# A change to a kernel

A Trainium2 kernel in raw Bass. Each change is traced through the code before it is run; then its result is given, and at the end why.

## The inputs

From the reference program:

~~~python
D_MODEL = 2048
BATCH = 1
SEQ = 256
DEPTH = 1
MEM_LEN = 256
XA_HEADS = 4
XA_HEAD_DIM = D_MODEL // XA_HEADS
MIX_WIDTH = D_MODEL
POOL_WIDTH = MIX_WIDTH // 2
POOL_WINDOWS = (2, 4, 8, 16)
POOL_GROUP = POOL_WIDTH // len(POOL_WINDOWS)
DN_HEAD_DIM = 128
DN_WIDTH = MIX_WIDTH - POOL_WIDTH
DN_HEADS = DN_WIDTH // DN_HEAD_DIM
DN_CONV = 4
DN_CHUNK = 64
IN_WIDTH = POOL_WIDTH + 4 * DN_WIDTH + 2 * DN_HEADS
D_FF = 256 * ((8 * D_MODEL // 3 + 255) // 256)
FFN_CONV = 3
EPS = 1e-6
HEAD_DIM = 128
MIX_WIDTH_2 = D_MODEL
NSA_HEADS = MIX_WIDTH_2 // 2 // HEAD_DIM
NSA_KV_GROUPS = 2
NSA_HPG = NSA_HEADS // NSA_KV_GROUPS
MOBA_HEADS = MIX_WIDTH_2 // 2 // HEAD_DIM
CMP_LEN = 32
CMP_STRIDE = 16
CMP_HIDDEN = HEAD_DIM
SEL_LEN = 64
SEL_TOPK = 16
WINDOW = 512
MOBA_BLOCK = 256
MOBA_TOPK = 3
D_FF_2 = 4 * D_MODEL
ROPE_THETA = 10000.0
NSA_Q_CHUNK = 64
MOBA_Q_CHUNK = 16
NSA_Q_W = NSA_HEADS * HEAD_DIM
NSA_KV_W = NSA_KV_GROUPS * HEAD_DIM
NSA_GATE_W = 3 * NSA_HEADS
def setup_inputs(seed=0):
    out = dict(first_inputs(seed))
    for name, value in second_inputs(seed + 1).items():
        if name != "x":
            out[name + "_2"] = value
    return out
def setup_inputs(seed=0):
    import zlib
    import numpy as np
    out = dict(_drawn_inputs(seed))
    spreads = {}
    factors = {'mix_norm_g': 3.356,
     'pool_scale': 4.976,
     'dn_norm_g': 6.804,
     'xa_norm_g': 8.0,
     'mem_norm_g': 8.0,
     'ffn_norm_g': 4.615,
     'ffn_conv_b': 8.0,
     'final_norm_g': 2.804,
     'b_ada_2': 3.421,
     'pre_norm_mix_2': 3.849,
     'post_norm_mix_2': 11.135,
     'cmp_k_pos_2': 8.0,
     'cmp_v_pos_2': 19.36,
     'pre_norm_ffn_2': 3.583,
     'post_norm_ffn_2': 12.682}
    for name, (base, spread) in spreads.items():
        noise = np.random.default_rng([zlib.crc32(name.encode()), seed]).standard_normal(out[name].shape)
        drawn = base * np.exp(spread * noise) if base else spread * noise
        out[name] = __import__('jax').numpy.asarray(drawn.astype(out[name].dtype))
    for name, factor in factors.items():
        out[name] = (out[name] * factor).astype(out[name].dtype)
    return out
~~~

## The kernel

This version passes the check below. Parts that the changes do not touch are left out, as marked.

~~~python
import numpy as np
from contextlib import ExitStack, contextmanager
import concourse.bass as bass
from concourse import mybir
F32 = mybir.dt.float32
F32R = mybir.dt.float32r
ALU = mybir.AluOpType
ACT = mybir.ActivationFunctionType
AX = mybir.AxisListType
P = 128
T = 256
NH = T // P
D = 2048
KT = D // P
EPS = 1e-6
# ... lines 16 to 19 left out
IN_W = 5136
# ... lines 21 to 24 left out
NSA_W = 2584
IN2_W = NSA_W + 3 * 1024
W2A = 432
UK = 4
NSLOT = 4
NRING = 4
LEAD = 2
# ... lines 32 to 85 left out
        self.seq = []
# ... lines 87 to 104 left out
        q.unit0, q.sub0, q.ev0, q.ada0 = units, subs, evs, adas
# ... lines 106 to 110 left out
        q.sub1, q.ev1, q.ada1 = subs, evs, adas
    assert adas == 24
    return {q.name: q for q in ph}
def program(nc, A, out):
    PH = plan()
    order = list(PH.values())
    with ExitStack() as ctx:
        sems = {}
        def S(name):
            if name not in sems:
                sems[name] = ctx.enter_context(nc.semaphore(name))
            return sems[name]
        def fixed(name, shape, dt=F32):
            return ctx.enter_context(nc.sbuf_tensor(name, shape, dt))
# ... lines 125 to 131 left out
        hhi = fixed("hhi", [P, KT, T], F32R)
        hlo = fixed("hlo", [P, KT, T], F32R)
# ... lines 134 to 139 left out
        gains = table("gains", KT)
        post_gain = table("post_gain", KT)
        shifts = fixed("shifts", [P, 2, KT])
# ... lines 143 to 153 left out
        fbx = [flat[:, 512 * i:512 * i + 512] for i in range(2)]
# ... lines 155 to 168 left out
        GP = ctx.enter_context(nc.psum_tensor("GP", [P, 4, 512], F32))
        TA = ctx.enter_context(nc.psum_tensor("TA", [P, 1024], F32))
        TB = ctx.enter_context(nc.psum_tensor("TB", [P, 1024], F32))
        norm_banks = [TA[:, 0:512], TA[:, 512:1024], TB[:, 0:512], GP[:, 2, :], GP[:, 3, :]]
# ... lines 173 to 180 stand in the diff
        STAGES |= {n: ("att", {k: (i if k == "go" else g if k in ("o", "hi", "lo") else u)
                               for k in ("go", "qk", "m", "e", "n", "t", "c", "o", "hi", "lo")})
                   for i, (n, u, g) in enumerate((("xatt", 0, 0), ("natt", 2, 8), ("matt", 14, 12)))}
        STAGES |= {n: ("turn", {"t": i, "c": i}) for n, i in (("qx", 0), ("n2", 4), ("m2", 7))}
        def N(stage, what, count=0):
            kind, before = STAGES[stage]
            return S(f"{kind}_{what}"), before[what] + count
        ident = C("ident")
        def rows(ap, n):
            return ap.unsqueeze(1).broadcast_to([ap.shape[0], n, ap.shape[1]])
# ... lines 191 to 200 left out
        ss = sm(2); ms = sm(2); rt = sm(2); rstd = sm(2)
        beta = sm(16); gdec = sm(16); zab = sm(32); za = zab[:, 0:16]; zb = zab[:, 16:32]; zc = sm(16); zd = sm(16); ze = sm(16)
        dtb = table("dtb"); ea = table("ea"); ex = [sm(32), zab]; gates = sm(48)
        s16 = [sm(16), zc]; m16 = [sm(16), zd]; r16 = [sm(16), ze]; i16 = [sm(16), gates[:, 0:16]]
        mx = [sm(4), sm(4)]; nm = [sm(4), sm(4)]; sme = [sm(4), sm(4)]; rc = [sm(4), sm(4)]
        ar = Arena()
        p1 = ar("p1", [P, NH, IN_W])
# ... lines 208 to 217 left out
        ar = Arena(); ar.at = norm_at
        pmat = ar("pmat", [P, 4, NH, T]); wpool = ar("wpool", [P, 4, 2, T])
        mixT = ar("mixT", [P, 2, T]); fpool = ar("fpool", [P, 2, T])
        ar = Arena(); ar.at = norm_at
        cbuf = [ar(f"cbuf{i}", [P, 4, T]) for i in range(3)]; csg = ar("csg", [P, 4, T])
        ar = Arena()
        xn = ar("xn", [P, NH, D])
        memt = ar("memt", [P, NH, D])
        ar = Arena()
        kv = ar("kv", [P, NH, 2 * D]); kTx = ar("kTx", [P, KT, T]); qTx = ar("qTx", [P, KT, T])
        xq = kv[:, :, 0:D]
        xpr = [kv[:, 0, 1024 * i:1024 * i + 1024].rearrange("p (a b) -> p a b", b=T) for i in range(2)]
        xpT = [kv[:, 1, 1024 * i:1024 * i + 1024].rearrange("p (a b c) -> p a b c", b=4, c=P) for i in range(2)]
        ar = Arena(); ar.at = arena0 + 4 * NH * 2 * D
# ... lines 232 to 245 stand in the diff
        scr2 = ar.at
        pr2 = [p2[:, i, 0:1024].rearrange("p (a b) -> p a b", b=T) for i in range(2)]
# ... lines 248 to 250 left out
        ar.at = cmp_at
        posT = ar("posT", [P, 2, 32]); w2c = ar("w2c", [P, 2, P]); hid = ar("hid", [P, 62])
        ar = Arena(); ar.at = scr2
# ... lines 254 to 256 left out
        ar = Arena(); ar.at = scr2 - 16384
        w1c = ar("w1c", [P, 32, P])
        ar = Arena()
        o2 = ar("o2", [P, NH, D]); junk = ar("junk", [P, D]); gpb = [ar("gpb0", [P, D])]; dg = [ar("dg0", [P, 4, P])]
        ar = Arena()
# ... lines 262 to 267 left out
        def loop(eng, n):
            if n == 1:
                yield 0
            else:
                with eng.Fori(0, n) as i:
                    yield i
# ... lines 274 to 281 left out
            def loop(self, i, n, per):
                start = self.n
                self.reg, self.per = i, per if n > 1 else 0
                yield
                assert self.n - start == per, (self.n - start, per)
                self.n, self.reg, self.per = start + n * per, 0, 0
# ... lines 288 to 445 left out
                nc.vector.tensor_scalar(nm[i % 2], mx[i % 2], -u["scale"], None, ALU.mult).then_inc(N(nm_, "m")[0], 1)
# ... lines 447 to 503 left out
        def turn_in2(pe, turn, nm_):
            for g, (_, _, cs) in enumerate(columns2(nm_)):
# ... lines 506 to 508 left out
                elif nm_ == "m2":
                    pe.wait_ge(*N("natt", "lo", 4))
# ... lines 511 to 514 left out
                m.then_inc(N(nm_, "t")[0], 1)
        def turn_in2_act(act, nm_):
# ... lines 517 to 524 stand in the diff
            return (v // 8, v % 8 + 1) if v % 8 >= LEAD else (v // 8 - 1, v % 8 + 9)
        def hooked(table, more={}):
            out = {at: list(fs) for at, fs in more.items()}
            for v_, f in table.items():
                t_, at = spot(v_)
                out.setdefault(at, []).append(lambda it, t_=t_, f=f: f() if it == t_ else None)
            return out
        ar = Arena(); ar.at = arena0 + 4 * NH * D
# ... lines 533 to 535 left out
        def unit_source(q, it, b, u):
# ... lines 537 to 552 left out
            if n.startswith("up2"):
                return wsrc(A["w_up_2"], (2 * it + b) * 512 + 2048 * int(n[3:]), 512, 0, u)
# ... lines 555 to 562 stand in the diff
                        dst = raw[j % NSLOT][:, :, :]
                    elif last_cols and b == 1:
                        src = wsrc(A["w_in_2"], NSA_W - W2A, W2A, 0, u)
                        dst = raw[j % NSLOT][:, :, 0:W2A]
                    else:
# ... lines 568 to 578 stand in the diff
                if q.name == "w_in2a":
                    iteration(q, n, True)
        @block.gpsimd
        def _(g):
            link = Chain(g, S("pool_step"))
            def rope(c0, n, h):
# ... lines 585 to 588 left out
                g.tensor_tensor(rp[1][:, 0:n, :], x2, sn, ALU.mult)
                g.tensor_tensor(rp[2][:, 0:n, :], x1, sn, ALU.mult)
# ... lines 591 to 598 stand in the diff
            g.dma_start(pmat[:, :, :, :].rearrange("p a b c -> p (a b c)"), A["pool_mats"]).then_inc(S("pool_in"), 16)
            g.dma_start(wpool[:, :, :, :], A["w_pool"]).then_inc(S("pool_in"), 16)
# ... lines 601 to 604 left out
            def joined(hf, e, level):
                a = slice(4 * e, 4 * e + 4)
                g.tensor_tensor(DN[hf]["MT"][:, a, :], DN[hf]["LT"][:, a, :], rows(level, 4), ALU.mult).then_inc(S("lv_m"), 1)
# ... lines 608 to 653 left out
            g.dma_start(memt[:, :, :], A["mem"].rearrange("b (h p) d -> p (b h) d", p=P)).then_inc(S("mem_in"), 16)
            for e in range(2):
                g.wait_ge(S(f"evac{e}"), 1 + PH["ffn1b"].ev1)
# ... lines 657 to 663 stand in the diff
                else:
                    for n, (phase, its, parts) in enumerate((("w_in2a", 3, [(KV0, 2)]),
                                                             ("w_in2a", 3, [(KV0 + 512, 2), (KV0 + 1024, 2), (0, 8)]),
                                                             ("w_in2b", 1, [(QM0, 8)]), ("w_in2b", 2, [(QM0 + 1024, 8)]))):
                        for e in range(2):
                            g.wait_ge(S(f"evac{e}"), 1 + PH[phase].ev0 + its)
# ... lines 670 to 680 left out
        def _(pe):
            def turn(dst, src, n=P):
                return pe.transpose(dst, src, ident[0:n, 0:n] if n != P else ident)
            def product(q, ahi, alo, ready, mid=None, end=None, first=None, points={}):
# ... lines 685 to 727 left out
            def norm(nm_):
                for q in range(4):
                    for h in range(NH):
                        g = q * NH + h
                        pe.wait_ge(*N(nm_, "xn", h + 1))
                        if g >= 5:
                            pe.wait_ge(*N(nm_, "f", g - 4))
                        bank = norm_banks[g % 5]
                        for k in range(4):
                            m = turn(bank[:, k * P:(k + 1) * P], xn_of[nm_][:, h, (4 * q + k) * P:(4 * q + k + 1) * P])
                        m.then_inc(N(nm_, "t")[0], 1)
            def raw_turn(s, k):
# ... lines 740 to 762 stand in the diff
            pe.wait_ge(S("pool_in"), 32)
            pe.wait_ge(S("ada_read"), 1 + PH["w_in"].ada1)
# ... lines 765 to 920 left out
            def dn_turn():
                for hf in range(NH):
# ... lines 923 to 925 left out
                    for h in range(8):
                        m = turn(AB[0][hf][:, h, :], DN[hf]["MT"][:, h, :])
# ... lines 928 to 937 stand in the diff
                        pe.wait_ge(S("kx_c"), g - 1)
                    for j in range(2):
# ... lines 940 to 947 stand in the diff
            pe.wait_ge(S("kx_c"), 8)
# ... lines 949 to 955 stand in the diff
                    pe.wait_ge(S("f1_conv"), it + base[1] + 1)
                    for f_ in range(4):
                        for h in range(NH):
                            m = turn(TA[:, f_ * T + h * P:f_ * T + h * P + P], tok[0][:, h, f_ * P:f_ * P + P])
                    m.then_inc(S("f1_tg"), 1)
                return f
            def ffn1_end(base):
                def f(it):
                    pe.wait_ge(S("evac1"), it + base[0] + 2)
                    pe.wait_ge(S("f1_f"), it + base[1] + 1)
                    for f_ in range(4):
                        for h in range(NH):
                            m = turn(TB[:, f_ * T + h * P:f_ * T + h * P + P], tok[1][:, h, f_ * P:f_ * P + P])
# ... lines 969 to 982 stand in the diff
                else:
# ... lines 984 to 996 left out
            def cmp_second(j):
# ... lines 998 to 1002 left out
                else:
                    for g in range(2):
# ... lines 1005 to 1011 stand in the diff
            for e in range(2):
                pe.wait_ge(S(f"evac{e}"), 1 + PH["w_in2c"].ev1)
            pe.wait_ge(S("ada_read"), 1 + PH["w_in2c"].ada1)
# ... lines 1015 to 1020 left out
            pe.wait_ge(*N("natt", "lo", 4))
# ... lines 1022 to 1027 left out
            product(PH["w_ob"], hhi, hlo, lambda u: N("matt", "lo", 4),
                    points={divmod(i + 1, 4): lambda i=i: gate_row(0, i) for i in range(4)})
# ... lines 1030 to 1046 left out
        def _(act):
            def split_hi(q, it, j):
                kind, b, u = q.seq[j]
                if kind == "a":
                    return
                act.wait_ge(S(f"raw_in{j % NSLOT}"), 16 * (it * (len(q.seq) // NSLOT) + q.unit0 // NSLOT + j // NSLOT + 1))
                g = b * q.units + u
                for s in range(2):
                    act.wait_ge(S("mm_done"), it * q.subs + (q.sub0 + 2 * g + s - NRING + 1) + NRING)
                    nc.scalar.copy(whi[(2 * g + s) % NRING][:, :, 0:q.width], raw[j % NSLOT][:, 2 * s:2 * s + 2, 0:q.width])\
                        .then_inc(S("hi_done"), 1)
# ... lines 1058 to 1073 left out
            def phase(q, hooks, peel=False, last={}, ahead=True, head={}):
# ... lines 1075 to 1085 left out
                if not same:
                    both = {at: hooks.get(at, []) + last.get(at, []) for at in hooks.keys() | last.keys()}
# ... lines 1088 to 1111 stand in the diff
                        e = b % 2
                        act.wait_ge(S("mm_done"), block_end(q, it, b) + NRING)
# ... lines 1114 to 1116 left out
                        if scale is not None:
                            act.wait_ge(S("raw_rs"), scale + 1)
                            for h in range(NH):
                                m = nc.scalar.activation(dst[:, h, bass.ds(col, q.width)], GP[:, 2 * e + h, 0:q.width], ACT.Copy,
                                                         scale=scale_of[scale][:, h:h + 1])
# ... lines 1122 to 1126 left out
            def root_mean(nm_, X, ready, dst):
                for h in range(NH):
                    for w in ready[h]:
                        act.wait_ge(*w)
                    nc.scalar.activation(dst(h), X[:, h, :], ACT.Square, accum_out=ss[:, h:h + 1]).then_inc(N(nm_, "ss")[0], 1)
                    act.wait_ge(*N(nm_, "ms", h + 1))
                    nc.scalar.activation(rt[:, h:h + 1], ms[:, h:h + 1], ACT.Sqrt).then_inc(N(nm_, "rt")[0], 1)
            def evacuated(name):
                return [[(S("evac0"), 1 + PH[name].ev1), (S("evac1"), 1 + PH[name].ev1)], []]
            def norm(nm_, X, ready, between=None):
                root_mean(nm_, X, ready, lambda h: xn_of[nm_][:, h, :])
                if between:
                    between()
                for g in range(8):
                    q, h = divmod(g, NH)
# ... lines 1142 to 1151 stand in the diff
            nc.scalar.activation(beta.rearrange("p (a b) -> p a b", b=8), bl, ACT.Sigmoid).then_inc(S("gp_b"), 1)
            act.wait_ge(S("gp_ax"), 1)
            nc.scalar.activation(zc, zb, ACT.Exp, scale=-1.0)
            nc.scalar.activation(ea, ea, ACT.Exp).then_inc(S("gp_e"), 1)
            for i in range(4):
# ... lines 1157 to 1159 left out
                nc.scalar.copy(mixT[:, :, :], v(TA, T)[:, 0:2, :]).then_inc(S("pool_mix"), 1)
# ... lines 1161 to 1224 left out
            def out_upper(hf):
                act.wait_ge(S("dn_yt"), hf + 1)
                nc.scalar.copy(hhi[:, 8:16, hf * P:hf * P + P], AB[0][hf]).then_inc(S("dn_hi"), 1)
# ... lines 1228 to 1234 left out
            out_upper(0)
# ... lines 1236 to 1261 stand in the diff
                    act.wait_ge(S("f1_tg"), it + fb0 + 1)
                    act.wait_ge(S("f1_lo"), it + fb0 + 1)
                    for f in range(4):
                        c = 16 * (it + fb0) + 4 * f
                        m = nc.scalar.activation(ft[:, f, :], v(TA, T)[:, f, :], ACT.Identity,
                                                 scale=ffn_w[:, bass.ds(c + 2, 1)], bias=ffn_w[:, bass.ds(c + 3, 1)])
                    m.then_inc(S("f1_a"), 1)
                    act.wait_ge(S("f1_conv"), it + fb0 + 2)
                    nc.scalar.activation(fsg[:, :, :], ft[:, :, :], ACT.Sigmoid).then_inc(S("f1_s"), 1)
                def up(it):
# ... lines 1272 to 1285 stand in the diff
                    act.wait_ge(S(f"evac{e}"), 1 + PH["w_in2a"].ev1)
                nc.scalar.activation(gates.rearrange("p (a b) -> p a b", b=24), p2[:, :, NSA_W - 24:NSA_W], ACT.Sigmoid)\
                    .then_inc(S("gates"), 1)
            def cmp_copy(j):
# ... lines 1290 to 1292 left out
                nc.scalar.copy(kTc, v(TA, T)[:, 0:2, :]).then_inc(S("cmp_kt"), 1)
# ... lines 1294 to 1302 left out
            hooks = {3: [lambda it: (nsa_gates(), cmp_copy(0))], 4: [lambda it: cmp_sigmoid(0)],
# ... lines 1304 to 1346 left out
        def _(dve):
# ... lines 1348 to 1393 left out
            def phase(q, hooks, peel=False, links=0, last={}, ahead=True, head={}):
# ... lines 1395 to 1408 left out
                if not same:
# ... lines 1410 to 1428 stand in the diff
                def hook(b):
                    def f(it):
                        e = b % 2
                        dve.wait_ge(S("mm_done"), block_end(q, it, b) + NRING)
                        c = bass.ds((q.nb * it + b) * 512, 512)
                        TTo(x[:, :, c], GP[:, 2 * e:2 * e + 2, :], x[:, :, c], ALU.add).then_inc(S(f"evac{e}"), 1)
                    return f
                return {(b + 1) * q.units + LEAD: [hook(b)] for b in range(q.nb)}
            def rsqrt_mean(nm_, h):
                r = slice(h, h + 1)
                dve.wait_ge(*N(nm_, "ss", h + 1))
                nc.vector.tensor_scalar(ms[:, r], ss[:, r], 1.0 / D, EPS, ALU.mult, ALU.add).then_inc(N(nm_, "ms")[0], 1)
                dve.wait_ge(*N(nm_, "rt", h + 1))
                link(nc.vector.reciprocal(rstd[:, r], rt[:, r]))
            def norm(nm_, X, gain, shift=None, between=None):
# ... lines 1444 to 1455 left out
                for g in range(8):
# ... lines 1457 to 1460 left out
                    if g >= 2:
                        dve.wait_ge(*N(nm_, "lo", g - 1))
# ... lines 1463 to 1469 left out
                low(7)
# ... lines 1471 to 1481 stand in the diff
            link(TTo(za.rearrange("p (a b) -> p a b", b=8), al, rows(dtb, 2), ALU.add))
# ... lines 1483 to 1612 left out
            for hf in range(NH):
# ... lines 1614 to 1628 stand in the diff
                    for s in (1, 2):
                        for f in range(4):
# ... lines 1631 to 1638 left out
                def up(it):
                    dve.wait_ge(S("f1_tu"), it + fb0 + 1)
                    TTo(ft[:, :, :], v(TB, T), ft[:, :, :], ALU.mult).then_inc(S("f1_f"), 1)
                    dve.wait_ge(S("f1_hi"), it + fb0 + 1)
                    TTo(flo[:, bass.ds(4 * it, 4), :], ft[:, :, :], fhi[:, bass.ds(4 * it, 4), :].bitcast(F32),
# ... lines 1644 to 1665 stand in the diff
                dve.wait_ge(S("cmp_in"), 64)
                if j:
# ... lines 1668 to 1747 left out
    arrays, A = {}, {}
# ... lines 1749 to 1751 left out
        A[name] = nc.dram_tensor("in_" + name, a.shape, F32, kind="ExternalInput").ap()
# ... lines 1753 to 1766 left out
    rows = {"gains": [column(n) for n in ("mix_norm_g", "xa_norm_g", "mem_norm_g", "ffn_norm_g", "pre_norm_mix_2", "pre_norm_ffn_2")],
            "post_gain": [column(n) for n in ("post_norm_mix_2", "post_norm_ffn_2")],
            "conv_w": [np.asarray(inputs["dn_conv_w"]).reshape(4, 24, P).transpose(2, 1, 0).reshape(P, 96)],
            "ffn_w": [ffn.transpose(2, 1, 0).reshape(P, -1)], "pool_s": [column("pool_scale")], "b_ada": [column("b_ada_2")],
            "cvec": [column("c_2")], "dtb": [across("dn_dt_bias")], "ea": [across("dn_a_log")], "ngb": [across("dn_norm_g")]}
# ... lines 1772 to 1782 left out
~~~

## The check

Each version is built for the chip and then run in the instruction-level simulator with its race detector on. The run must end, and the outputs must be finite and agree with the reference within bounds. A version can fail by a data race, a semaphore race, a deadlock, NaN or inf, wrong values, a read of memory that it has not written, or a refusal by the build. The simulator fills memory that was never written with NaN and refuses most reads of bytes that still belong to an earlier tile.

## Change 1, to the kernel above

~~~diff
--- before.py
+++ after.py
@@ -173,8 +173,8 @@
         def C(name, lo=0, n=None):
             a, w = CAT[name]
             return cst[:, a + lo:a + (w if n is None else lo + n)]
-        STAGES, grown = {}, dict.fromkeys(("ss", "ms", "rt", "xn", "t", "f", "hi", "lo"), 0)
-        for n in ("mix", "fin", "pre2", "post0", "pf2", "post1"):
+        STAGES, grown = {}, dict(ss=24, ms=5, rt=5, xn=0, t=40, f=8, hi=40, lo=40)
+        for n in ("post0", "pf2", "post1"):
             STAGES[n] = ("norm", dict(grown))
             for k, m in (("ss", 2), ("ms", 2), ("rt", 2)) + (n not in ("fin", "post0", "post1")) * (("xn", 2), ("t", 8), ("f", 8), ("hi", 8), ("lo", 8)):
                 grown[k] += m
@@ -232,14 +232,16 @@
         mhi = ar("mhi", [P, KT, T], F32R); mlo = ar("mlo", [P, KT, T], F32R)
         square = ar("square", [P, D])
         ss2, ms2, rt2 = gdec[:, 0:2], gdec[:, 2:4], gdec[:, 4:6]
-        scale_of = [gdec[:, 6 + 2 * s:8 + 2 * s] for s in range(3)]
+        scale_of = [nm[0][:, 0:2]] + [gdec[:, 4 + 2 * s:6 + 2 * s] for s in range(1, 4)]
+        ssm = [mx[0][:, 0:2], mx[0][:, 2:4], mx[1][:, 0:2]]
         ar = Arena()
         bhi = ar("bhi", [P, KT, T], F32R); blo = ar("blo", [P, KT, T], F32R)
         fhi = nc.alloc_sbuf_tensor_at("fhi", [P, 24, T], F32R, offset=hh0); flo = ar("flo", [P, 24, T], F32R)
         tok = [ar(f"tok{i}", [P, NH, 512]) for i in range(2)]
         ft = ar("ft", [P, 4, T]); fsg = ar("fsg", [P, 4, T])
         ar = Arena()
-        xn_f = ar("xn_f", [P, NH, D]); fgb = ar("fgb", [P, D])
+        xg = ar("xg", [P, NH, D]); fgb = ar("fgb", [P, D]); xn_f = ar("xn_f", [P, NH, D])
+        fsums, fsum, fmean, froot, frs = beta, *(s16[0][:, 4 * i:4 * i + 4] for i in range(4))
         ar = Arena()
         p2 = ar("p2", [P, NH, IN2_W])
         qT2 = ar("qT2", [P, 8, T]); kT2 = ar("kT2", [P, 8, T])
@@ -517,8 +519,9 @@
             for g, (dst, a, _) in enumerate(columns2(nm_)):
                 act.wait_ge(*N(nm_, "t", g + 1))
                 m = nc.scalar.copy(dst[:, a:a + 4, :], v((TA, TB)[g % 2], T)).then_inc(N(nm_, "c")[0], 1)
-        xn_of = {"mix": xn, "pre2": xn_f, "pf2": None}
-        raws = [(memt, 2, mhi, mlo), (x, 1, hhi, hlo), (x, 3, bhi, blo)]
+        xn_of = {"pf2": None}
+        raws = [(x, 0, hhi, hlo), (memt, 2, mhi, mlo), (x, 1, hhi, hlo), (x, 3, bhi, blo)]
+        pre2_bank = [TA[:, 0:512], TA[:, 512:1024], TB[:, 0:512], GP[:, 3, :]]
         def raw_bank(n):
             return TA[:, 512 * (n % 2):512 * (n % 2) + 512]
         def spot(v):
@@ -555,8 +558,10 @@
             return wsrc(A["w_down_2"], (2 * it + b) * 512, 512, 4 * int(n[5:]), u)
         @block.sync
         def _(sp):
-            def iteration(q, it, last_cols=False):
+            def iteration(q, it, last_cols=False, slots=None):
                 for j, (kind, b, u) in enumerate(q.seq):
+                    if slots is not None and j not in slots:
+                        continue
                     sp.wait_ge(S("unit_used"), (it * len(q.seq) + (q.unit0 + j - NSLOT + 1)) * 2 + CREDIT)
                     if kind == "a":
                         src = wsrc(A["w_ada_2"], (it + q.ada0) * 512, 512, 0, u)
@@ -568,11 +573,22 @@
                         src = unit_source(q, it, b, u)
                         dst = raw[j % NSLOT][:, :, 0:q.width]
                     sp.dma_start(dst, src).then_inc(S(f"raw_in{j % NSLOT}"), 16)
-            for h in range(NH):
-                sp.dma_start(x[:, h, :], A["x"][0, h * P:(h + 1) * P, :]).then_inc(S(f"x_in{h}"), 16)
+            def columns(k):
+                c = slice(512 * k, 512 * k + 512)
+                sp.dma_start(x[:, :, c], A["x"][0].rearrange("(h p) d -> p h d", p=P)[:, :, c]).then_inc(S(f"x_in{k}"), 16)
+            columns(0)
             sp.dma_start(cst[:, 0:2 * P], A["const"][:, 0:2 * P]).then_inc(S("early_in"), 16)
             sp.dma_start(tab[:, :], A["tables"]).then_inc(S("tab_in"), 16)
-            for q in order:
+            iteration(order[0], 0, slots=[0])
+            columns(1)
+            iteration(order[0], 0, slots=[1])
+            columns(2)
+            iteration(order[0], 0, slots=[2])
+            columns(3)
+            iteration(order[0], 0, slots=range(3, len(order[0].seq)))
+            with loop(sp, order[0].n - 1) as i:
+                iteration(order[0], i + 1)
+            for q in order[1:]:
                 n = q.n - 1 if q.name == "w_in2a" else q.n
                 with loop(sp, n) as it:
                     iteration(q, it)
@@ -591,8 +607,8 @@
                 link(g.tensor_tensor(rp[3][:, 0:n, :], x2, cs, ALU.mult))
                 g.tensor_tensor(x1, rp[0][:, 0:n, :], rp[1][:, 0:n, :], ALU.subtract)
                 link(g.tensor_tensor(x2, rp[3][:, 0:n, :], rp[2][:, 0:n, :], ALU.add))
-            for h in range(NH):
-                g.wait_ge(S(f"x_in{h}"), 16)
+            for k in range(4):
+                g.wait_ge(S(f"x_in{k}"), 16)
             g.dma_start(cst[:, 2 * P:], A["const"][:, 2 * P:]).then_inc(S("cst_in"), 16)
             for e in range(2):
                 g.wait_ge(S(f"evac{e}"), 1 + PH["w_in"].ev0 + 4)
@@ -657,7 +673,7 @@
             g.dma_start(fgb[:, :], A["final_norm_g"].partition_broadcast(P)).then_inc(S("fgb_in"), 16)
             for j, w in enumerate(("cmp_k_w1_2", "cmp_v_w1_2")):
                 if j == 0:
-                    g.wait_ge(*N("pre2", "lo", 8))
+                    g.wait_ge(S("norm_lo"), 40)
                     for dst, name in ((posT[:, 0, :], "cmp_k_pos_2"), (posT[:, 1, :], "cmp_v_pos_2"),
                                       (w2c[:, 0, :], "cmp_k_w2_2"), (w2c[:, 1, :], "cmp_v_w2_2")):
                         g.dma_start(dst, A[name]).then_inc(S("cmp_in"), 16)
@@ -740,23 +756,27 @@
                 n = 8 * s + k
                 X = raws[s][0]
                 if s == 0:
+                    pe.wait_ge(S(f"x_in{k // 2}"), 16)
+                elif s == 1:
                     pe.wait_ge(S("mem_in"), 16)
-                elif s == 1:
+                elif s == 2:
                     pe.wait_ge(S("evac0"), 1 + PH["mix_out"].ev1)
                     pe.wait_ge(S("evac1"), 1 + PH["mix_out"].ev1)
                 else:
                     pe.wait_ge(S(f"evac{k // 2 % 2}"), 2 + PH["xo"].ev0 + k // 4)
                 if n >= 2:
-                    pe.wait_ge(S("raw_lo"), n - 1)
+                    pe.wait_ge(S("norm_lo"), n - 1)
                 for j in range(2):
                     for h in range(NH):
                         m = turn(raw_bank(n)[:, j * T + h * P:j * T + h * P + P], X[:, h, (2 * k + j) * P:(2 * k + j + 1) * P])
-                m.then_inc(S("raw_t"), 1)
+                m.then_inc(S("norm_t"), 1)
             def unit_of(v):
                 return v // 8, v % 8 // 4, v % 4
             pe.wait_ge(S("early_in"), 16)
-            norm("mix")
-            product(PH["w_in"], hhi, hlo, lambda u: N("mix", "lo", 2 * u + 2))
+            for k in range(4):
+                raw_turn(0, k)
+            product(PH["w_in"], hhi, hlo, lambda u: (S("norm_lo"), 2 * u + 2), first=lambda: None,
+                    points={(0, 0, u): lambda u=u: (raw_turn(0, 2 * u + 4), raw_turn(0, 2 * u + 5)) for u in range(2)})
             for e in range(2):
                 pe.wait_ge(S(f"evac{e}"), 1 + PH["w_in"].ev1)
             pe.wait_ge(S("cst_in"), 16)
@@ -928,10 +948,10 @@
                     m.then_inc(S("dn_yt"), 1)
             pe.wait_ge(S("pool_lo"), 4)
             product(PH["mix_out"], hhi, hlo, lambda u: (S("dn_lo"), 2) if u >= 2 else (S("pool_lo"), 4),
-                    first=lambda: None, points={(0, 0, 1): dn_turn} | {unit_of(6 + k): lambda k=k: raw_turn(0, k) for k in range(8)})
-            product(PH["xkva"], mhi, mlo, lambda u: (S("raw_lo"), 2 * u + 2))
-            product(PH["xkvb"], mhi, mlo, lambda u: (S("raw_lo"), 8),
-                    first=lambda: None, points={unit_of(2 * k): lambda k=k: raw_turn(1, k) for k in range(8)})
+                    first=lambda: None, points={(0, 0, 1): dn_turn} | {unit_of(6 + k): lambda k=k: raw_turn(1, k) for k in range(8)})
+            product(PH["xkva"], mhi, mlo, lambda u: (S("norm_lo"), 8 + 2 * u + 2))
+            product(PH["xkvb"], mhi, mlo, lambda u: (S("norm_lo"), 16),
+                    first=lambda: None, points={unit_of(2 * k): lambda k=k: raw_turn(2, k) for k in range(8)})
             def key_turn(k):
                 for g in (2 * k, 2 * k + 1):
                     if g >= 2:
@@ -940,8 +960,8 @@
                         for h in range(NH):
                             m = turn(raw_bank(g)[:, j * T + h * P:j * T + h * P + P], kv[:, h, (2 * g + j) * P:(2 * g + j + 1) * P])
                     m.then_inc(S("kx_t"), 1)
-            product(PH["xq"], hhi, hlo, lambda u: (S("raw_lo"), 8 + 2 * u + 2),
-                    first=lambda: pe.wait_ge(S("raw_lo"), 16), points={unit_of(k): lambda k=k: key_turn(k) for k in range(4)})
+            product(PH["xq"], hhi, hlo, lambda u: (S("norm_lo"), 16 + 2 * u + 2),
+                    first=lambda: pe.wait_ge(S("norm_lo"), 24), points={unit_of(k): lambda k=k: key_turn(k) for k in range(4)})
             for e in range(2):
                 pe.wait_ge(S(f"evac{e}"), 1 + PH["xq"].ev1)
             pe.wait_ge(S("ada_read"), 1 + PH["xq"].ada1)
@@ -949,7 +969,7 @@
             turn_in(pe, turn, "qx", kv, 0, 0)
             attention_pe(pe, turn, "xatt", cross_units())
             product(PH["xo"], hhi, hlo, lambda u: N("xatt", "lo", 8), first=lambda: None,
-                    points={unit_of(v_): lambda k=k: raw_turn(2, k) for k, v_ in enumerate((6, 7, 10, 11, 14, 15))})
+                    points={unit_of(v_): lambda k=k: raw_turn(3, k) for k, v_ in enumerate((6, 7, 10, 11, 14, 15))})
             def ffn1_mid(base):
                 def f(it):
                     pe.wait_ge(S("evac0"), it + base[0] + 2)
@@ -969,14 +989,26 @@
                     m.then_inc(S("f1_tu"), 1)
                 return f
             ba, bb = (PH["ffn1a"].ev0, 0), (PH["ffn1b"].ev0, 6)
-            rest = product(PH["ffn1a"], bhi, blo, lambda u: (S("raw_lo"), 16 + 2 * u + 2), ffn1_mid(ba), ffn1_end(ba),
-                           points={(0, 0, 1): lambda: (raw_turn(2, 6), raw_turn(2, 7))})
+            rest = product(PH["ffn1a"], bhi, blo, lambda u: (S("norm_lo"), 24 + 2 * u + 2), ffn1_mid(ba), ffn1_end(ba),
+                           points={(0, 0, 1): lambda: (raw_turn(3, 6), raw_turn(3, 7))})
             product(PH["down1a"], fhi, flo, lambda u: (S("f1_lo"), u + 2), first=rest)
-            rest = product(PH["ffn1b"], bhi, blo, lambda u: (S("raw_lo"), 24), ffn1_mid(bb), ffn1_end(bb))
+            rest = product(PH["ffn1b"], bhi, blo, lambda u: (S("norm_lo"), 32), ffn1_mid(bb), ffn1_end(bb))
             product(PH["down1b"], fhi, flo, lambda u: (S("f1_lo"), 6 + u + 2), first=rest)
-            norm("pre2")
-            product(PH["w_in2a"], hhi, hlo, lambda u: N("pre2", "lo", 2 * u + 2))
-            product(PH["w_in2b"], hhi, hlo, lambda u: N("pre2", "lo", 8))
+            def pre2_turn(g):
+                pe.wait_ge(*((S("p2_x"), g // 2) if g >= 2 else (S("p2_x0"), 1)))
+                if g == 3:
+                    pe.wait_ge(S("evac1"), 1 + PH["down1b"].ev1)
+                if g >= 4:
+                    pe.wait_ge(S("norm_f"), g - 3)
+                for j in range(2):
+                    for h in range(NH):
+                        m = turn(pre2_bank[g % 4][:, j * T + h * P:j * T + h * P + P], xn_f[:, h, (2 * g + j) * P:(2 * g + j + 1) * P])
+                m.then_inc(S("norm_t"), 1)
+            for g in range(4):
+                pre2_turn(g)
+            product(PH["w_in2a"], hhi, hlo, lambda u: (S("norm_lo"), 32 + 2 * u + 2), first=lambda: None,
+                    points={(0, 0, u): lambda u=u: (pre2_turn(2 * u + 4), pre2_turn(2 * u + 5)) for u in range(2)})
+            product(PH["w_in2b"], hhi, hlo, lambda u: (S("norm_lo"), 40))
             def cmp_turn(j):
                 if j == 0:
                     pe.wait_ge(S("rope_done"), 1)
@@ -1005,7 +1037,7 @@
                         m = pe.matmul(TB[0:CMP_N, g * P:g * P + P], hid[:, 15 * g:15 * g + 15], w2c[:, 1, :],
                                       start=True, stop=True)
                 m.then_inc(S("cmp_o"), 1)
-            product(PH["w_in2c"], hhi, hlo, lambda u: N("pre2", "lo", 8),
+            product(PH["w_in2c"], hhi, hlo, lambda u: (S("norm_lo"), 40),
                     points={(0, 0): lambda: cmp_turn(0), (0, 1): lambda: cmp_first(0),
                             (0, 2): lambda: (cmp_second(0), cmp_turn(1)),
                             (1, 1): lambda: cmp_first(1), (1, 2): lambda: cmp_second(1)})
@@ -1088,24 +1120,27 @@
                     body(q, q.n - 1, (nq, 0) if nq is not None else None, both)
             def raw_square(s, hs=(0, 1)):
                 if s == 0:
+                    for k in range(4):
+                        act.wait_ge(S(f"x_in{k}"), 16)
+                elif s == 1:
                     act.wait_ge(S("mem_in"), 16)
                 else:
                     for e in range(2):
-                        act.wait_ge(S(f"evac{e}"), 1 + PH[("", "mix_out", "xo")[s]].ev1)
+                        act.wait_ge(S(f"evac{e}"), 1 + PH[("mix_out", "xo")[s - 2]].ev1)
                 for h in hs:
                     if 2 * s + h:
-                        act.wait_ge(S("raw_ss"), 2 * s + h)
-                    nc.scalar.activation(square[:, :], raws[s][0][:, h, :], ACT.Square, accum_out=ss2[:, h:h + 1]).then_inc(S("raw_ss"), 1)
+                        act.wait_ge(S("norm_ss"), 2 * s + h)
+                    nc.scalar.activation(square[:, :], raws[s][0][:, h, :], ACT.Square, accum_out=(ss2 if s else ssm[0])[:, h:h + 1]).then_inc(S("norm_ss"), 1)
             def raw_root(s):
-                act.wait_ge(S("raw_ms"), s + 1)
-                nc.scalar.activation(rt2, ms2, ACT.Sqrt).then_inc(S("raw_rt"), 1)
+                act.wait_ge(S("norm_ms"), s + 1)
+                nc.scalar.activation(rt2 if s else ssm[2], ms2 if s else ssm[1], ACT.Sqrt).then_inc(S("norm_rt"), 1)
             def raw_upper(s, k):
                 n = 8 * s + k
-                act.wait_ge(S("raw_t"), n + 1)
+                act.wait_ge(S("norm_t"), n + 1)
                 _, g_, hi, _ = raws[s]
                 for j in range(2):
                     m = nc.scalar.activation(hi[:, 2 * k + j, :], raw_bank(n)[:, j * T:j * T + T], ACT.Copy, scale=gains[:, g_, 2 * k + j:2 * k + j + 1])
-                m.then_inc(S("raw_hi"), 1)
+                m.then_inc(S("norm_hi"), 1)
             def store(q, dst, base=0, lastcol=None, scale=None):
                 def hook(b):
                     def f(it):
@@ -1142,10 +1177,18 @@
                     act.wait_ge(*N(nm_, "f", g + 1))
                     nc.scalar.copy(hhi[:, 4 * q:4 * q + 4, h * P:h * P + P], fbx[g % 2].rearrange("p (a b) -> p a b", b=P))\
                         .then_inc(N(nm_, "hi")[0], 1)
-            norm("mix", x, [[(S("x_in0"), 16)], [(S("x_in1"), 16)]], lambda: [split_hi(order[0], 0, j) for j in range(LEAD)])
             act.wait_ge(S("tab_in"), 16)
+            raw_upper(0, 0)
+            raw_upper(0, 1)
+            split_hi(order[0], 0, 0)
+            raw_upper(0, 2)
+            raw_upper(0, 3)
+            split_hi(order[0], 0, 1)
+            for k in range(4, 8):
+                raw_upper(0, k)
             nc.scalar.activation(csig[:, :], cvec[:, :], ACT.Sigmoid).then_inc(S("csig"), 1)
-            phase(PH["w_in"], store(PH["w_in"], p1), ahead=False)
+            phase(PH["w_in"], store(PH["w_in"], p1, scale=0), ahead=False,
+                  head={3: [lambda it: raw_square(0, (0,))], 4: [lambda it: raw_square(0, (1,))], 5: [lambda it: raw_root(0)]})
             for e in range(2):
                 act.wait_ge(S(f"evac{e}"), 1 + PH["w_in"].ev1)
             bl = p1[:, :, IN_W - 16:IN_W - 8]
@@ -1236,26 +1279,26 @@
             out_upper(1)
             def uppers(s, spots):
                 return {v_: (lambda k=k: raw_upper(s, k)) for k, v_ in enumerate(spots)}
-            phase(PH["mix_out"], hooked({6: lambda: raw_square(0, (0,)), 7: lambda: raw_square(0, (1,)), 11: lambda: raw_root(0)},
-                                        hooked(uppers(0, range(8, 16)))), peel=True)
-            phase(PH["xkva"], store(PH["xkva"], kv, scale=0))
-            phase(PH["xkvb"], hooked({3: lambda: raw_square(1, (0,)), 5: lambda: raw_square(1, (1,)), 9: lambda: raw_root(1)},
-                                     hooked(uppers(1, range(2, 18, 2)), store(PH["xkvb"], kv, base=2048, scale=0))), peel=True)
+            phase(PH["mix_out"], hooked({6: lambda: raw_square(1, (0,)), 7: lambda: raw_square(1, (1,)), 11: lambda: raw_root(1)},
+                                        hooked(uppers(1, range(8, 16)))), peel=True)
+            phase(PH["xkva"], store(PH["xkva"], kv, scale=1))
+            phase(PH["xkvb"], hooked({3: lambda: raw_square(2, (0,)), 5: lambda: raw_square(2, (1,)), 9: lambda: raw_root(2)},
+                                     hooked(uppers(2, range(2, 18, 2)), store(PH["xkvb"], kv, base=2048, scale=1))), peel=True)
             def key_copy(k):
                 for g in (2 * k, 2 * k + 1):
                     act.wait_ge(S("kx_t"), g + 1)
                     nc.scalar.copy(kTx[:, 2 * g:2 * g + 2, :], raw_bank(g).rearrange("p (a b) -> p a b", b=T)).then_inc(S("kx_c"), 1)
-            phase(PH["xq"], hooked({2 + k: lambda k=k: key_copy(k) for k in range(4)}, store(PH["xq"], kv, scale=1)), peel=True)
+            phase(PH["xq"], hooked({2 + k: lambda k=k: key_copy(k) for k in range(4)}, store(PH["xq"], kv, scale=2)), peel=True)
             turn_in_act(act, "qx", qTx)
             attention_act(act, "xatt", cross_units())
-            phase(PH["xo"], hooked(uppers(2, (8, 9, 12, 13, 16, 17))), peel=True)
+            phase(PH["xo"], hooked(uppers(3, (8, 9, 12, 13, 16, 17))), peel=True)
             def ffn1(q, fb0):
                 def evac(e):
                     def f(it):
                         act.wait_ge(S("mm_done"), block_end(q, it, e) + NRING)
-                        act.wait_ge(S("raw_rs"), 3)
+                        act.wait_ge(S("raw_rs"), 4)
                         for h in range(NH):
-                            m = nc.scalar.activation(tok[e][:, h, :], GP[:, 2 * e + h, :], ACT.Copy, scale=scale_of[2][:, h:h + 1])
+                            m = nc.scalar.activation(tok[e][:, h, :], GP[:, 2 * e + h, :], ACT.Copy, scale=scale_of[3][:, h:h + 1])
                         m.then_inc(S(f"evac{e}"), 1)
                     return f
                 def gate(it):
@@ -1272,14 +1315,37 @@
                     act.wait_ge(S("f1_f"), it + fb0 + 2)
                     nc.scalar.copy(fhi[:, bass.ds(4 * it, 4), :], ft[:, :, :]).then_inc(S("f1_hi"), 1)
                 return {q.units + LEAD: [evac(0)], 2 * q.units: [gate], 2 * q.units + LEAD: [evac(1), up]}
-            phase(PH["ffn1a"], ffn1(PH["ffn1a"], 0), head={3: [lambda it: raw_square(2)],
-                                                           4: [lambda it: (raw_upper(2, 6), raw_upper(2, 7), raw_root(2))]})
+            phase(PH["ffn1a"], ffn1(PH["ffn1a"], 0), head={3: [lambda it: raw_square(3)],
+                                                           4: [lambda it: (raw_upper(3, 6), raw_upper(3, 7), raw_root(3))]})
             phase(PH["down1a"], {})
             phase(PH["ffn1b"], ffn1(PH["ffn1b"], 6))
-            phase(PH["down1b"], {})
-            root_mean("fin", x, evacuated("down1b"), lambda h: xn_f[:, h, :])
-            norm("pre2", x, [[(S("fin_x"), h + 1)] for h in range(NH)])
-            phase(PH["w_in2a"], store(PH["w_in2a"], p2, lastcol=NSA_W - W2A))
+            def final_squares(b, i):
+                c = slice(512 * b, 512 * b + 512)
+                act.wait_ge(*((S("fin_g"), b + 1) if i else (S(f"evac{b % 2}"), 2 + PH["down1b"].ev0 + b // 2)))
+                for h in range(NH):
+                    if 4 * b + 2 * i + h:
+                        act.wait_ge(S("norm_ss"), 8 + 4 * b + 2 * i + h)
+                    nc.scalar.activation(xn_f[:, 0, 0:512], (xg if i else x)[:, h, c], ACT.Square,
+                                         accum_out=fsums[:, 8 * i + 4 * h + b:8 * i + 4 * h + b + 1]).then_inc(S("norm_ss"), 1)
+            phase(PH["down1b"], {8: [lambda it: final_squares(0, 0)], 9: [lambda it: final_squares(0, 1)],
+                                 13: [lambda it: final_squares(1, 0)], 14: [lambda it: final_squares(1, 1)],
+                                 18: [lambda it: final_squares(2, 0)], 19: [lambda it: final_squares(2, 1)]})
+            final_squares(3, 0)
+            final_squares(3, 1)
+            act.wait_ge(S("norm_ms"), 5)
+            nc.scalar.activation(froot, fmean, ACT.Sqrt).then_inc(S("norm_rt"), 1)
+            act.wait_ge(S("raw_rs"), 5)
+            def pre2_scaled(k):
+                for h in range(NH):
+                    m = nc.scalar.activation(xn_f[:, h, 512 * k:512 * k + 512], xg[:, h, 512 * k:512 * k + 512], ACT.Copy, scale=frs[:, 2 + h:3 + h])
+                m.then_inc(S("p2_x"), 1)
+            pre2_scaled(1)
+            for g in range(8):
+                if g in (2, 4):
+                    pre2_scaled(g // 2 + 1)
+                act.wait_ge(S("norm_f"), g + 1)
+                nc.scalar.copy(hhi[:, 2 * g:2 * g + 2, :], fbx[g % 2].rearrange("p (a b) -> p a b", b=T)).then_inc(S("norm_hi"), 1)
+            phase(PH["w_in2a"], store(PH["w_in2a"], p2, lastcol=NSA_W - W2A), head={5: [lambda it: act.wait_ge(S("fin_x"), 2)]})
             phase(PH["w_in2b"], store(PH["w_in2b"], p2, base=NSA_W))
             def nsa_gates():
                 for e in range(2):
@@ -1410,19 +1476,19 @@
                     both = {at: hooks.get(at, []) + last.get(at, []) for at in hooks.keys() | last.keys()}
                     body(q, q.n - 1, (nq, 0) if nq is not None else None, both)
             def raw_mean(s):
-                dve.wait_ge(S("raw_ss"), 2 * s + 2)
-                nc.vector.tensor_scalar(ms2, ss2, 1.0 / D, EPS, ALU.mult, ALU.add).then_inc(S("raw_ms"), 1)
+                dve.wait_ge(S("norm_ss"), 2 * s + 2)
+                nc.vector.tensor_scalar(ms2 if s else ssm[1], ss2 if s else ssm[0], 1.0 / D, EPS, ALU.mult, ALU.add).then_inc(S("norm_ms"), 1)
             def raw_scale(s):
-                dve.wait_ge(S("raw_rt"), s + 1)
-                nc.vector.reciprocal(scale_of[s], rt2).then_inc(S("raw_rs"), 1)
+                dve.wait_ge(S("norm_rt"), s + 1)
+                nc.vector.reciprocal(scale_of[s], rt2 if s else ssm[2]).then_inc(S("raw_rs"), 1)
             def raw_lower(s, k):
                 n = 8 * s + k
-                dve.wait_ge(S("raw_hi"), n + 1)
+                dve.wait_ge(S("norm_hi"), n + 1)
                 _, g_, hi, lo = raws[s]
                 for j in range(2):
                     m = nc.vector.scalar_tensor_tensor(lo[:, 2 * k + j, :], raw_bank(n)[:, j * T:j * T + T], gains[:, g_, 2 * k + j:2 * k + j + 1],
                                                        hi[:, 2 * k + j, :].bitcast(F32), ALU.mult, ALU.subtract)
-                m.then_inc(S("raw_lo"), 1)
+                m.then_inc(S("norm_lo"), 1)
             def lowers(s, spots):
                 return {v_: (lambda k=k: raw_lower(s, k)) for k, v_ in enumerate(spots)}
             def add_to_x(q):
@@ -1471,11 +1537,18 @@
             for name, n in (("unit_used", CREDIT), ("mm_done", NRING), ("evac0", 1), ("evac1", 1), ("ada_sum", 1),
                             ("ada_read", 1), ("f1_lo", 1), ("f2_lo", 2), ("f1_conv", 1), ("f1_f", 1), ("f2_q0", 1), ("f2_q1", 1)):
                 dve.sem_inc(S(name), n)
-            norm("mix", x, gains[:, 0, :], between=lambda: (dve.wait_ge(S("tab_in"), 16),
-                                                            [split_lo(order[0], 0, j) for j in range(LEAD)]))
+            dve.wait_ge(S("tab_in"), 16)
+            raw_lower(0, 0)
+            raw_lower(0, 1)
+            split_lo(order[0], 0, 0)
+            raw_lower(0, 2)
+            raw_lower(0, 3)
+            split_lo(order[0], 0, 1)
+            for k in range(4, 8):
+                raw_lower(0, k)
             dve.wait_ge(S("csig"), 1)
             link(TTo(csig[:, :], csig[:, :], cvec[:, :], ALU.mult))
-            phase(PH["w_in"], {}, ahead=False)
+            phase(PH["w_in"], {}, ahead=False, head={4: [lambda it: raw_mean(0)], 5: [lambda it: raw_scale(0)]})
             dve.wait_ge(S("cst_in"), 16)
             dve.wait_ge(S("gp_b"), 1)
             al = p1[:, :, IN_W - 8:IN_W]
@@ -1614,15 +1687,15 @@
                 t = slice(hf * P, hf * P + P)
                 dve.wait_ge(S("dn_hi"), hf + 1)
                 TTo(hlo[:, 8:16, t], AB[0][hf], hhi[:, 8:16, t].bitcast(F32), ALU.subtract).then_inc(S("dn_lo"), 1)
-            phase(PH["mix_out"], hooked({9: lambda: raw_mean(0), 12: lambda: raw_scale(0)},
-                                        hooked(lowers(0, range(8, 16)), add_to_x(PH["mix_out"]))), peel=True)
+            phase(PH["mix_out"], hooked({9: lambda: raw_mean(1), 12: lambda: raw_scale(1)},
+                                        hooked(lowers(1, range(8, 16)), add_to_x(PH["mix_out"]))), peel=True)
             phase(PH["xkva"], {})
-            phase(PH["xkvb"], hooked({7: lambda: raw_mean(1), 11: lambda: raw_scale(1)}, hooked(lowers(1, range(2, 18, 2)))), peel=True)
+            phase(PH["xkvb"], hooked({7: lambda: raw_mean(2), 11: lambda: raw_scale(2)}, hooked(lowers(2, range(2, 18, 2)))), peel=True)
             phase(PH["xq"], {})
             dve.wait_ge(*N("qx", "c", 4))
             dve.sem_inc(N("xatt", "go")[0], 1)
             attention_dve(dve, link, "xatt", cross_units())
-            phase(PH["xo"], hooked(lowers(2, (8, 9, 12, 13, 16, 17)), add_to_x(PH["xo"])), peel=True)
+            phase(PH["xo"], hooked(lowers(3, (8, 9, 12, 13, 16, 17)), add_to_x(PH["xo"])), peel=True)
             def ffn1(q, fb0):
                 def gate(it):
                     dve.wait_ge(S("f1_a"), it + fb0 + 1)
@@ -1644,22 +1717,56 @@
                         ALU.subtract).then_inc(S("f1_lo"), 1)
                 return {2 * q.units: [gate], 2 * q.units + LEAD: [up]}
             phase(PH["ffn1a"], ffn1(PH["ffn1a"], 0), links=2,
-                  head={3: [lambda it: raw_mean(2)], 4: [lambda it: (raw_lower(2, 6), raw_lower(2, 7), raw_scale(2))]})
+                  head={3: [lambda it: raw_mean(3)], 4: [lambda it: (raw_lower(3, 6), raw_lower(3, 7), raw_scale(3))]})
             phase(PH["down1a"], add_to_x(PH["down1a"]))
             phase(PH["ffn1b"], ffn1(PH["ffn1b"], 6), links=2)
-            phase(PH["down1b"], add_to_x(PH["down1b"]))
-            dve.wait_ge(S("fgb_in"), 16)
-            for h in range(NH):
-                rsqrt_mean("fin", h)
-                nc.vector.scalar_tensor_tensor(x[:, h, :], x[:, h, :], rstd[:, h:h + 1], fgb[:, :], ALU.mult, ALU.mult)\
-                    .then_inc(S("fin_x"), 1)
             def modulation(j, c0, gi):
                 link(TTo(shifts[:, j, :], mod[:, c0:c0 + 16], b_ada[:, c0:c0 + 16], ALU.add))
                 link(TTo(mod[:, c0 + 16:c0 + 32], mod[:, c0 + 16:c0 + 32], b_ada[:, c0 + 16:c0 + 32], ALU.add))
                 link(nc.vector.scalar_tensor_tensor(gains[:, gi, :], mod[:, c0 + 16:c0 + 32], 1.0, gains[:, gi, :], ALU.add, ALU.mult))
-            modulation(0, 0, 4)
-            norm("pre2", x, gains[:, 4, :], shifts[:, 0, :])
-            phase(PH["w_in2a"], {})
+            def final_gain(b):
+                if b == 0:
+                    dve.wait_ge(S("fgb_in"), 16)
+                dve.wait_ge(S(f"evac{b % 2}"), 2 + PH["down1b"].ev0 + b // 2)
+                c = slice(512 * b, 512 * b + 512)
+                TTo(xg[:, :, c], x[:, :, c], rows(fgb[:, c], NH), ALU.mult).then_inc(S("fin_g"), 1)
+            hooks = add_to_x(PH["down1b"])
+            for b in range(4):
+                hooks[5 * b + 7] = hooks[5 * b + 7] + [lambda it, b=b: final_gain(b)]
+            hooks[4] = [lambda it: modulation(0, 0, 4)]
+            phase(PH["down1b"], hooks)
+            dve.wait_ge(S("norm_ss"), 24)
+            link(nc.vector.tensor_reduce(fsum, fsums.rearrange("p (a b) -> p a b", b=4), AX.X, ALU.add))
+            link(nc.vector.tensor_scalar(fmean[:, 0:2], fsum[:, 0:2], 1.0 / D, EPS, ALU.mult, ALU.add))
+            link(nc.vector.tensor_scalar(fmean[:, 2:4], fsum[:, 2:4], 1.0 / D, None, ALU.mult))
+            nc.vector.scalar_tensor_tensor(fmean[:, 2:4], fmean[:, 0:2], EPS, fmean[:, 2:4], ALU.mult, ALU.add).then_inc(S("norm_ms"), 1)
+            dve.wait_ge(S("norm_rt"), 5)
+            nc.vector.reciprocal(frs, froot).then_inc(S("raw_rs"), 1)
+            dve.wait_ge(S("raw_rs"), 5)
+            for h in range(NH):
+                m = nc.vector.tensor_scalar(xn_f[:, h, 0:512], xg[:, h, 0:512], frs[:, 2 + h:3 + h], None, ALU.mult)
+            m.then_inc(S("p2_x0"), 1)
+            def pre2_full(g):
+                dve.wait_ge(S("norm_t"), 32 + g + 1)
+                if g >= 2:
+                    dve.wait_ge(S("norm_lo"), 32 + g - 1)
+                for j in range(2):
+                    kt = 2 * g + j
+                    m = nc.vector.tensor_scalar(fbx[g % 2][:, j * T:j * T + T], pre2_bank[g % 4][:, j * T:j * T + T], gains[:, 4, kt:kt + 1],
+                                                shifts[:, 0, kt:kt + 1], ALU.mult, ALU.add)
+                m.then_inc(S("norm_f"), 1)
+            def pre2_lower(g):
+                dve.wait_ge(S("norm_hi"), 32 + g + 1)
+                a = slice(2 * g, 2 * g + 2)
+                TTo(hlo[:, a, :], fbx[g % 2].rearrange("p (a b) -> p a b", b=T), hhi[:, a, :].bitcast(F32), ALU.subtract).then_inc(S("norm_lo"), 1)
+            pre2_full(0)
+            for g in range(1, 8):
+                pre2_full(g)
+                pre2_lower(g - 1)
+            pre2_lower(7)
+            def final_x(h):
+                nc.vector.tensor_scalar(x[:, h, :], xg[:, h, :], frs[:, h:h + 1], None, ALU.mult).then_inc(S("fin_x"), 1)
+            phase(PH["w_in2a"], {}, head={3: [lambda it: final_x(0)], 4: [lambda it: final_x(1)]})
             phase(PH["w_in2b"], {})
             def cmp_blocks(j):
                 dve.wait_ge(S("cmp_kt"), j + 1)
~~~

### Trace

1. Hunks in order.
 - STAGES: bases become ss=24, ms=5, rt=5, t=40, f=8, hi=40, lo=40; `mix`, `fin` and `pre2` leave.
 - Buffers: `scale_of[0]` moves to `nm[0]`, the others to `gdec[6:12]`; `ssm` sits in `mx`. `xg`, `fgb`, `xn_f` lie in one arena; `fsums` is `beta`, four 4-column parts are `s16[0]`.
 - raws gains x/gain 0 in front; `pre2_bank` is TA0, TA1, TB0, GP3.
 - SP: x loads as four column blocks between the first weight slots.
 - Pool: waits x_in0..3, and norm_lo 40.
 - PE: raw turns feed w_in; raw_* become norm_*, indices shift by one; pre2 turns are interleaved with w_in2a.
 - ACT and DVE: the w_in scale moves to evacuation; squares, gain and modulation move into down1b; a combined pre2 norm; final x is written in w_in2a.

2. Counts. Raw stages 0..3 give norm_ss 8, norm_ms 4, norm_rt 4, norm_t/hi/lo 32, raw_rs 4. `final_squares` runs 4 blocks × 2 × 2 = 16, so ss is 24. One mean and one root give 5 and 5. Pre2 adds eight t, f, hi and lo: 40, 8, 40, 40. These equal the literals, and raw_rs 5 is the `frs` increment. Each of these semaphores is raised by one engine, so no wait can be met by a different engine's increment.

3. Start of w_in. `raw_turn(0,k)` waits `x_in{k//2}`; k covers columns 256k to 256k+255, inside block k//2. Turns 0..3 alternate TA0 and TA1; turn 2 waits norm_lo 1, turn 3 norm_lo 2. ACT does uppers 0, 1, split 0, uppers 2, 3, split 1, then 4..7; DVE mirrors it with lowers. Point (0,0,0) issues turns 4, 5 and point (0,0,1) issues 6, 7. Unit 2 needs norm_lo 6 and unit 3 needs 8; both follow their turns whether a point stands before or after its unit. The splits need mm_done 1..4, which the initial NRING gives. Gains are read after `tab_in` on both engines. No cycle.

4. Is the scale ready at the first store? ACT squares at positions 3 and 4 and roots at 5; DVE means at 4 and scales at 5; the store is at 4+2=6 and waits raw_rs 1. Each side waits only on work placed earlier by the other. `square[:, :]` lies at arena0+65536..73728, beyond p1's 41088 bytes. Pool's pmat loads wait for evac counts that follow the first scaled store, hence follow the squares. The `nm[0]` value must last through w_in; the printed softmax writes to `nm` come later.

5. SP. Slots 0, 1, 2, then the rest, keep the original unit order; `loop(sp, order[0].n - 1)` with `i + 1` covers the remaining iterations. Each x_in semaphore has one DMA and is waited for at 16.

6. Do the final buffers overlap live data in down1b? bhi is 0–16 KiB, blo 16–32, flo 32–56. xg is 0–16, fgb 16–24, xn_f 24–40. PE reads flo in down1b. The junk target `xn_f[:, 0, 0:512]` is 24–26 KiB, inside blo, whose readers ended with ffn1b; ACT first waits for down1b's block 0 evacuation. Row h=1 of xn_f, 32–40 KiB, does meet flo. Its first writes follow norm_ss 24 on DVE and raw_rs 5 on ACT, which follow `final_squares(3,0)` waiting for evac1 of block 3, so PE is done. hhi, over fhi, is written later still.

7. down1b hooks. 44 FFN tiles less 24 leave 20, hence five units; add_to_x keys are 7, 12, 17, 22 if nb is 4, matching `5 * b + 7`. nb is set in left-out lines; 20 units also divide by NSLOT. ACT at 8 waits for evac0 from DVE's 7; at 9 for fin_g 1, also from 7. At 18 and 19 it waits on DVE's 17. Block 3 is taken after the phase. Each wait needs only already split units. Could `final_gain` read x too early on the same engine? It waits for its own evac increment. Successive squares wait on the previous norm_ss, ordering the junk rewrite.

8. `hooks[4]` runs `modulation`, with three links, and phase is called without `links=`. Chain.loop asserts a per-trip link count. With n=1 and a differing next phase, the printed `if not same:` body handles the last iteration; whether an assertion encloses it is in left-out lines. Whether mod columns 0..31 are complete by then also rests on left-out ada placement. Neither gives a printed failure.

9. Mathematics. fsums index 8i+4h+b, reduced by fours, gives entry 2i+h. fmean[0:2] is mean(x²)+EPS; fmean[2:4] is mean((xg)²)+EPS·(mean(x²)+EPS). The reciprocal root of the latter is the product of both rstds for pre2; frs[0:2] gives final x. The dependent DVE operations are linked. All four froot entries are written.

10. Pre2 pipeline. Turns 0, 1 need columns 0..511, written by DVE before p2_x0. Turns 2, 3 need p2_x 1, turns 4, 5 p2_x 2, turns 6, 7 p2_x 3; ACT makes the latter two before g=2 and g=4. DVE does full 0, full 1, lower 0, and onward to full 7, lower 6, lower 7. Unit 0 needs lower 1, behind full 2, whose turn is among the first four. Unit 1 needs lower 3, behind full 4, from point 0; unit 2 needs lower 5, behind full 6, from point 1. Weight units 0 and 1 are split ahead by LEAD, so ACT need not leave its loop first. No cycle.

11. PSUM. The Trainium skill's PSUM page calls any two engines in one bank and quadrant a collision. Turn 3 enters GP3 after evac1 of down1b. Turn 4 re-enters TA0 after norm_f 1, turn 7 re-enters GP3 after norm_f 4. GP3 is then needed by w_in2a block 1; block 0's unit 3 waits norm_lo 40, which follows full 7's read. fbx[g%2] is rewritten only after norm_lo 32+g−1, behind both ACT's copy and DVE's subtraction.

12. End of the region. p2 stores overwrite xg, fgb and xn_f. The first store is at 6; ACT waits fin_x 2 at 5, after DVE's final_x at 3 and 4. PE's reads of xn_f precede block 0's mm_done. Pool's cmp loads wait norm_lo 40 and land beyond p2. pf2 starts from f=8 and t=40, matching.

13. Weighing: no printed line yields a fault. The riskiest new access is xn_f's second row over flo, closed by `final_squares(3, 0)` waiting for evac1 before norm_ss reaches 24. What remains is the unseen link accounting and ada timing of `modulation` in down1b, a build assertion or a race if wrong. The forecast is a pass.

Verdict before the run: it passes the check (chance of passing: 80 in 100).

### Result

The version passed the check. It also gave the right result on a Trainium2 chip.

## Why change 1 passed

A near version failed with a data race:

~~~text
RaceCondition: Single-core race (core 0)
READ(raw2) without proper synchronization with prior op WRITE(raw2) that updates raw_in2 to 1456, but this READ only waited on raw_in2 >= 1440. The prior op is SDMA packets on HWDGE queue of SP (qSPDynamicHW) engines 0,1,2,3,4,5,6,7,8,9,10,11,12,13,14,15 (#368 on engine 0).
Prior Instruction I-1720 :  SP DMACopy out=[dt.float32@raw2_set:[[2048, 128], [512, 4], [1, 512]], R64[SP_bcreg0_lo:SP_bcreg0_hi]] in=[dt.float32@in_w_ada_2_set:R[SP_tmp_1718][[12288, 128], [1572864, 4], [1, 512]], R64[SP_bcreg0_lo:SP_bcreg0_hi]] queue=qSPDynamicHW mode=Copy oob_is_err=True cce_op=AluOpType.bypass single_packet=False ant_dge_precooked=True  update:S[raw_in2]+=16
[cut]
~~~

From that version to this one:

~~~diff
--- before.py
+++ after.py
@@ -1768,5 +1768,4 @@
                 nc.vector.tensor_scalar(x[:, h, :], xg[:, h, :], frs[:, h:h + 1], None, ALU.mult).then_inc(S("fin_x"), 1)
             phase(PH["w_in2a"], {}, head={3: [lambda it: final_x(0)], 4: [lambda it: final_x(1)]})
-            phase(PH["w_in2a"], {})
             phase(PH["w_in2b"], {})
             def cmp_blocks(j):
~~~

The change rewrites the whole DVE sequence from `down1b` into `w_in2a`. SP, PE and ACT each pass through `w_in2a` once, so DVE must do so once too. The line that keeps this is the single `phase(PH["w_in2a"], {}, head={3: [lambda it: final_x(0)], 4: [lambda it: final_x(1)]})`, which replaced the old plain call.

The near version kept `phase(PH["w_in2a"], {})` behind it. DVE would then walk the phase's weight units a second time, waiting for raw_in counts that had already been reached, while SP loads later units into the same slots. The message shows this pattern: a READ of raw2 waited only on raw_in2 >= 1440, while the SP load from `in_w_ada_2` into raw2 raises it to 1456. That is 16 short, exactly one load. The message does not name the reader; likely it is DVE in its repeated walk. DVE's split body and the release of `unit_used` are in left-out lines, so any extra slot credit from the second walk is also only likely.

The deciding rule comes from the code and the message: in this kernel a slot read must follow a wait for the count of the load it consumes, its own engine's or one passed on by another engine's signal, as ACT's `raw_in` wait is by `hi_done`. The DMA page agrees that only the full increment shows that the data landed.

In the passing version DVE therefore takes each slot of the phase once; fin_x and norm_lo advance the same in both versions.

The trace in hindsight. The forecast was right. Steps 2, 10 and 12 carry most of it: the counts close at 24, 5, 5, 40, 8, 40, 40, the pre2 pipeline has no cycle, and `final_x` is placed before the first p2 store. The trace never counted how often each engine passes through `w_in2a`, which is where the near version broke.

Step 4 is false in "Each side waits only on work placed earlier by the other": `raw_mean(0)` at DVE's 4 waits for norm_ss 2 from ACT's 4, and `raw_scale(0)` at 5 for the root at ACT's 5, the same positions. No cycle follows.

Steps 7, 8 and 12 rested partly on left-out lines: nb, the link assertion, ada placement, and the place of the cmp buffers. The pass settles them for the simulator; the separate chip run gave the right result.

To carry over. When hooks are attached to a phase call in a kernel whose engines share ring slots by running counts, count that each engine still runs each phase exactly once and that the old call has gone.
